# A change to a kernel

A Trainium2 kernel in Tile. Each change is traced through the code before it is run; then its result is given, and at the end why.

## The inputs

From the reference program:

~~~python
D_MODEL = 1024
BATCH = 1
SEQ = 256
DEPTH = 2
GRID_W = 64
CTX_LEN = 256
HEAD_DIM = 64
NA_HEADS = 8
NA_WIDTH = NA_HEADS * HEAD_DIM
NA_WIN_ROWS = 8
NA_WIN_COLS = 16
NA_QBLOCK_COLS = 16
NA_KBLOCK_COLS = 2 * NA_WIN_COLS
LRU_WIDTH = D_MODEL // 2
LRU_BLOCKS = 8
LRU_BLOCK = LRU_WIDTH // LRU_BLOCKS
LRU_CONV_W = 4
LRU_C = 8.0
MIX_WIDTH = NA_WIDTH + LRU_WIDTH
MIX_IN_WIDTH = 3 * NA_WIDTH + 2 * LRU_WIDTH
FNET_GROUPS = 4
N_EXPERTS = 16
N_EXPERT_GROUPS = 4
EXPERTS_PER_GROUP = N_EXPERTS // N_EXPERT_GROUPS
TOP_K = 2
D_FF_EXPERT = 512
N_EVEN_LAYERS = (DEPTH + 1) // 2
N_ODD_LAYERS = DEPTH // 2
RMS_EPS = 1e-6
MASK_VALUE = -1e30
kernel_name = "hybrid_na_rglru_fnet_grouped_moe"
~~~

The reference program's inputs, by name, type and shape:

~~~text
x: float32 [1, 256, 1024]
c: float32 [1, 1024]
ctx: float32 [1, 256, 1024]
c_ctx: float32 [1024]
ada_w: float32 [2, 1024, 6144]
ada_b: float32 [2, 6144]
norm_mix: float32 [2, 1024]
norm_ffn: float32 [2, 1024]
mix_w_in: float32 [1, 1024, 2560]
mix_w_out: float32 [1, 1024, 1024]
na_q_norm: float32 [1, 64]
na_k_norm: float32 [1, 64]
na_rpb: float32 [1, 8, 15, 31]
lru_conv_w: float32 [1, 4, 512]
lru_conv_b: float32 [1, 512]
lru_gate_r_w: float32 [1, 2, 8, 64, 64]
lru_gate_r_b: float32 [1, 2, 512]
lru_gate_i_w: float32 [1, 2, 8, 64, 64]
lru_gate_i_b: float32 [1, 2, 512]
lru_lambda: float32 [1, 2, 512]
fnet_w_out: float32 [1, 1024, 1024]
router_w: float32 [1024, 16]
router_bias: float32 [16]
moe_w_gate: float32 [2, 16, 1024, 512]
moe_w_up: float32 [2, 16, 1024, 512]
moe_w_down: float32 [2, 16, 512, 1024]
~~~

## The kernel

This version passes the check below. Parts that the changes do not touch are left out, as marked.

~~~python
from collections import deque
from contextlib import ExitStack, nullcontext
import concourse.bass as bass
import concourse.tile as tile
from concourse import mybir
from concourse._compat import with_exitstack
F32 = mybir.dt.float32
F32R = mybir.dt.float32r
BF16 = mybir.dt.bfloat16
I32 = mybir.dt.int32
AF = mybir.ActivationFunctionType
ALU = mybir.AluOpType
AX = mybir.AxisListType
D = 1024
T = 256
NH = 8
NE = 16
CAP = 64
EPS = 1e-6
NEG = 1e30
# ... lines 21 to 37 stand in the diff
W_V = ('01001010', '00001321', '22220000')
HALVES = (0, 512, 1024)
CUTS = (0, 256, 512, 768, 1024)
class Chunk:
    def __init__(self, stream, name, src, by_cols=False):
        self.stream = stream
        self.name = name
        self.by_cols = by_cols
        self.src = [src[i] for i in range(2)]
        self.n = src.shape[2]
# ... lines 48 to 51 left out
    def __getitem__(self, index):
        _, k, *cols = index
# ... lines 54 to 61 left out
    def used(self, k):
        if (k + 1) % self.n == 0:
            self.done(k // self.n)
    def keep(self, i):
        return self.stream.where.pop((self.name, i))[0]
class Stream:
    def __init__(self, nc, pool, n):
        self.nc = nc
        self.pool = pool
        self.free = deque(range(n))
        self.items = deque()
        self.where = {}
        self.chunks = {}
# ... lines 75 to 77 left out
    def add(self, items):
        for it in items:
            self.items.extend([(it, 0), (it, 1)] if isinstance(it, Chunk) else [it])
# ... lines 81 to 98 left out
    def get(self, name):
        return self.chunks[name]
# ... lines 101 to 127 left out
):
    nc = tc.nc
    ve, ac, te, gp = nc.vector, nc.scalar, nc.tensor, nc.gpsimd
    ENG = {"v": ve, "g": gp}
    const = ctx.enter_context(tc.tile_pool(name="const", bufs=1))
    slots = ctx.enter_context(tc.tile_pool(name="slots", bufs=1))
    data = ctx.enter_context(tc.tile_pool(name="data", bufs=1))
    tiny = ctx.enter_context(tc.tile_pool(name="tiny", bufs=1))
    ps = ctx.enter_context(tc.tile_pool(name="ps", bufs=4, space=bass.MemoryType.PSUM))
    def acc(name="acc"):
        return ps.tile([128, 512], F32, tag="acc", name=name)
    def wps(name="w"):
        return ps.tile([128, 512], F32, tag="w", name=name, bufs=3)
    def gps(name="g"):
        return ps.tile([128, 512], F32, tag="g", name=name, bufs=1)
    def buf(name, tag, size, bufs):
        return data.tile([128, size], F32, tag=tag, name=name, bufs=bufs)
    def t8k(name):
        return buf(name, "t8k", 2048, 2)
    def t4k(name):
        return buf(name, "t4k", 1024, 4)
    def t2k(name):
        return buf(name, "t2k", 520, 4)
    def t1k(name):
        return buf(name, "t1k", 256, 2)
    def a8(name, shape):
        return data.tile(shape, F32, tag="a8", name=name)
    def b8(name, shape):
        return data.tile(shape, F32, tag="b8", name=name)
    def tn(shape, name, dt=F32, bufs=1):
        return tiny.tile(shape, dt, tag=name, name=name, bufs=bufs)
    st = Stream(nc, slots, NSLOT)
    def ada_item(l, j):
        return st.chunk(("a", l, j), ada_w[l, j])
    def win_item(i):
        return st.chunk(("win", i), w_in[i])
    def exp_items(l):
        order = [(n, p) for p in range(NE // 2) for n in "gud"]
        if l == 1:
            order[-6:] = [(n, p) for ns in ("gu", "d") for p in (6, 7) for n in ns]
        r = []
        for n, p in order:
            pair = [st.chunk((n, l, e), {"g": moe_g, "u": moe_u, "d": moe_d}[n][l, e], n == "d")
                    for e in (2 * p, 2 * p + 1)]
            if (l, n, p) == (1, "d", 7):
# ... lines 173 to 180 stand in the diff
    smA = data.tile([94, 128], F32, tag="t1k", name="smA", bufs=2)
    smB = data.tile([96, 128], F32, tag="t1k", name="smB", bufs=2)
    cst = const.tile([128, 352], F32, name="cst")
    rw = const.tile([128, 8, 32], F32, name="rw")
    rb = const.tile([128, NE], F32, name="rb")
    nc.sync.dma_start(out=smA, in_=small[0:94, :])
    nc.sync.dma_start(out=smB, in_=small[94:190, :])
    nc.sync.dma_start(out=cst, in_=consts)
    ident = cst[:, 0:128]
    ones = cst[:, 128:256]
    iota1 = cst[:, 256:320]
    ties = cst[:, 320:336].rearrange("p (a b) -> p a b", a=4)
    pick = cst[:, 336:352]
    xt = data.tile([128, 2, D], F32, tag="x", name="xt")
    xc = b8("xc", [128, 2, D])
# ... lines 196 to 210 left out
    for tb in range(2):
        nc.sync.dma_start(out=xt[:, tb], in_=x_in[tb * 128:(tb + 1) * 128, :])
    for tb in range(2):
# ... lines 214 to 227 left out
    g_ffn = [cols[:, 32:40], cols[:, 40:48]]
# ... lines 229 to 235 left out
    ada_b = [cols[:, 94:142], cols[:, 142:190]]
    sc32 = const.tile([128, 8, 32], F32, name="sc32")
# ... lines 238 to 240 left out
    ve.tensor_scalar(qn8, qn, 0.125, None, op0=ALU.mult)
    eps = const.tile([128, 1], F32, name="eps")
    ve.memset(eps, EPS)
    junk = const.tile([128, 1], F32, name="junk")
    cnt = const.tile([128, 2, 128], BF16, name="cnt")
    before = t1k("before")[:, 0:128]
# ... lines 247 to 249 left out
    modc = [const.tile([128, 48], F32, name=f"modc{l}") for l in range(2)]
    modx = const.tile([128, 16], F32, name="modx")
    a_col = {}
    def table(f, dep):
        return ac.activation(junk, dep, f, scale=0.0, bias=eps)
    def ada_te(l, parts, with_ctx=False, ps_=gps, after=None, used=None, late=False):
        p = ps_("gv")
        m = 32 * len(parts)
        for k in range(8):
            for q, (W, c, _) in enumerate(parts):
                te.matmul(out=p[32 * q:32 * q + 32, 0:128], lhsT=sc32[:, k, :], rhs=W[:, k, c:c + 128],
                          start=(k == 0), stop=(k == 7))
            if used:
                used(k)
        r = t1k("gvr")
        with tc.issue_after(after.ins) if after else nullcontext():
            ac.activation(r[0:m, 0:128], p[0:m, 0:128], AF.Copy)
        def turn():
            te.transpose(p[:, 128:128 + m], r[0:m, 0:128], ident[0:m, 0:m])
            return finish
        def finish():
            q = 0
            while q < len(parts):
                o, n = parts[q][2], 1
                while q + n < len(parts) and parts[q + n][2] == o + n:
                    n += 1
                for first, dst in ((128, modc[l]), (129, modx))[:2 if with_ctx else 1]:
                    e = first + 32 * (q + n - 1) + 1
# ... lines 278 to 286 stand in the diff
            yield
        second = ada_te(l, [(W, q * 128, 4 * j + q) for q in range(4)], ps_=wps, used=W.used, late=True)
# ... lines 289 to 308 stand in the diff
        eng.tensor_tensor(dst_l, src, dst_h.bitcast(F32), op=ALU.subtract)
    def split_w(W, eng=gp):
        t = t4k("wp").bitcast(F32R)
        h, lo = t[:, 0:512], t[:, 512:1024]
        with tc.high_priority(PRI):
            split(h, W, lo, eng)
        return h, lo
    def mm3(p, lhs, rhs, start, stop):
        te.matmul(out=p, lhsT=lhs[0], rhs=rhs[0], start=start, stop=False)
        te.matmul(out=p, lhsT=lhs[0], rhs=rhs[1], start=False, stop=False)
        te.matmul(out=p, lhsT=lhs[1], rhs=rhs[0], start=False, stop=stop)
    def scale_col(name, mod, o, gain, s=slice(0, 8)):
        if name not in a_col:
            a_col[name] = const.tile([128, 8], F32, name=name)
        ve.scalar_tensor_tensor(a_col[name][:, s], mod[:, o + s.start:o + s.stop], 1.0, gain[:, s],
                                op0=ALU.add, op1=ALU.mult)
        return a_col[name]
    def gate_rows(l, o):
        dg = t4k("dg")
        dv = dg.rearrange("p (k c) -> p k c", k=8)
        gp.tensor_tensor(dv, ident[:, None, :].to_broadcast([128, 8, 128]),
                         modc[l][:, o:o + 8, None].to_broadcast([128, 8, 128]), op=ALU.mult)
        g = data.tile([128, D], F32, tag="gate", name="gate")
        for h in range(2):
            p = wps("gb")
            te.matmul(out=p, lhsT=ones, rhs=dg[:, h * 512:(h + 1) * 512], start=True, stop=True)
            ac.activation(g[:, h * 512:(h + 1) * 512], p, AF.Copy)
        return g
    def rms_scale(src, dst, tb):
        ss = tn([128, 1], "ss", bufs=2)
        jk = t2k("jk")[:, 0:512].bitcast(BF16)
        ac.activation(jk, src[:, tb], AF.Square, accum_out=ss)
        rs = tn([128, 1], "rs", bufs=2)
        ac.activation(rs, ss, AF.Sqrt, scale=1.0 / D, bias=eps)
        ve.reciprocal(rs, rs)
        return ve.tensor_scalar(dst[:, tb], src[:, tb], rs, None, op0=ALU.mult)
    class Task:
        def __init__(self, *gens):
            self.gens = deque(gens)
        def __call__(self, n=1):
            while n > 0 and self.gens:
                if next(self.gens[0], self) is self:
                    self.gens.popleft()
                else:
                    n -= 1
            return not self.gens
# ... lines 355 to 359 left out
        ac.activation(z, z, AF.Exp, scale=-1.0)
# ... lines 361 to 365 left out
        ve.tensor_scalar(den, z, 2.0, None, op0=ALU.add)
        ve.reciprocal(den, den)
        s1 = tn([128, 8], "sp3")
        ve.tensor_tensor(s1, z, den, op=ALU.mult)
        s2 = tn([128, 8], "sp4")
        ve.tensor_tensor(s2, s1, s1, op=ALU.mult)
# ... lines 372 to 376 left out
        ve.tensor_tensor(pl, pl, s1, op=ALU.mult)
        ve.scalar_tensor_tensor(pl, pl, 2.0, neg, op0=ALU.mult, op1=ALU.add)
        ve.tensor_scalar(spm8, pl, -8.0, None, op0=ALU.mult)
        ve.tensor_scalar(sp4, pl, 4.0, None, op0=ALU.mult)
# ... lines 381 to 383 left out
    xn = a8("xn", [128, 2, D])
    for tb in range(2):
        rms_scale(xt, xn, tb)
    for tb in range(2):
        rms_scale(xc, xc, tb)
    def transposed(k):
        p = wps("tp")
# ... lines 391 to 411 left out
    def channels(p, w, n, k):
        for b in range(4):
            c = slice(b * 128, (b + 1) * 128)
            first, last = (True, True) if n == 512 else (b % 2 == 0, b % 2 == 1)
            mm3(p[b], (w[0][:, c], w[1][:, c]), (hH[k][:, 0:n], hL[k][:, 0:n]), k == 0 and first, k == 7 and last)
    xp = [acc("xb") for _ in range(4)]
# ... lines 418 to 420 left out
    for u in range(len(units0) + 1):
        if u < len(units0):
            ks = units0[u]
            ada_first(ks)
            tp = {k: transposed(k) for k in ks}
# ... lines 426 to 430 left out
        if u:
            for k in units0[u - 1]:
                channels(xp, wx.pop(k), 512, k)
    s_bg = [a_s[0].keep(i) for i in range(2)]
    s_kq = [a_s[2].keep(i) for i in range(2)]
    bg = [st.tile(s, "bg") for s in s_bg]
    bias_t = [t[:, 0:1536].rearrange("p (h m c) -> p h m c", h=4, m=6) for t in bg]
    gw = [t[:, 1536:2048].rearrange("p (d b j) -> p d b j", d=2, b=4) for t in bg]
    for g in range(2):
        nc.sync.dma_start(out=gw[g], in_=gate_w[:, g])
    named = {"K": [win_item(WK)], "G": [win_item(WGB)], "V": [win_item(WV)],
             "B": [(bias_t[i], na_bias[:, 4 * i:4 * i + 4]) for i in range(2)],
             "o": [st.chunk(("wo", 1), w_out[1])], "p": [st.chunk(("wo", 0), w_out[0])]}
    ada = iter(ADA)
# ... lines 445 to 454 stand in the diff
            c.done(i)
    kT, qg = (st.tile(s, "kq") for s in s_kq)
    kr = [qg[:, 512 * t:512 * t + 512] for t in range(4)]
    kT = kT.rearrange("p (h t) -> p h t", h=4)
    qT = qg[:, 0:1024].rearrange("p (h t) -> p h t", h=4)
    gTf = qg[:, 1024:2048]
    gT = gTf.rearrange("p (b t) -> p b t", b=4)
    xcT = a8("xcT", [128, 4, 512])
    xvs = []
    for cb in range(4):
        xv = t2k("xb").rearrange("p (s t) -> p s t", s=2)
        gp.memset(xv[:, :, 0:2], 0.0)
        gp.memset(xv[:, :, 258:260], 0.0)
        ac.activation(xv[:, :, 2:258], xp[cb].rearrange("p (s t) -> p s t", s=2), AF.Copy)
        xvs.append(xv)
    def convolution():
        for cb in range(4):
# ... lines 472 to 493 left out
    def head_norm(ps_, dstT, gain):
        n = len(ps_)
        ss = tn([128, 4, 8], "hs", bufs=2)
# ... lines 497 to 514 left out
    yl = data.tile([128, D], F32, tag="gate", name="yl")
    yv = yl.rearrange("p (b t) -> p b t", b=4)
    class Recurrence:
        def __init__(self, d):
            self.d = d
        def gates(self):
# ... lines 521 to 525 left out
                    p = wps("gp")
# ... lines 527 to 532 left out
        def scan(self):
# ... lines 534 to 542 left out
            for cb in range(4):
# ... lines 544 to 546 left out
                ac.activation(R[:, cb], R[:, cb], AF.Sqrt)
                yield
            for cb in range(4):
                ve.scalar_tensor_tensor(A[:, cb], A[:, cb], 1.0, R[:, cb], op0=ALU.add, op1=ALU.mult)
                ve.tensor_scalar(R[:, cb], t2[cb][:, 0:512], -1.0, 1.0, op0=ALU.mult, op1=ALU.add)
                gp.tensor_tensor(I[:, cb], I[:, cb], A[:, cb], op=ALU.mult)
                yield
            for cb in range(4):
                h = A[:, cb]
                if d == 0:
                    ve.tensor_tensor_scan(h[:, 256:512], R[:, cb, 256:512], I[:, cb, 256:512], 0.0,
                                          op0=ALU.mult, op1=ALU.add)
                    ve.tensor_tensor_scan(yv[:, cb], R[:, cb, 0:256], I[:, cb, 0:256], h[:, 511:512],
                                          op0=ALU.mult, op1=ALU.add)
                else:
                    ve.tensor_tensor_scan(h[:, ::-1], R[:, cb, ::-1], I[:, cb, ::-1], 0.0, op0=ALU.mult, op1=ALU.add)
# ... lines 563 to 569 stand in the diff
    scan = [Task(r.scan()) for r in rec]
    side = Task(*[ada_step(*a) for a in ADA])
    qp = [acc("qp") for _ in range(2)]
    for n, _ in enumerate(gemm(st.get(("win", WQ)), lambda w, k: rows(qp, w, 2, k), EQ)):
        conv(1)
        side(int(W_Q[n]))
# ... lines 576 to 578 left out
    qr = [t2k("qr")[:, 0:512] for _ in range(2)]
    evacuate(qp, qr)
    side(1)
    kp = [acc("kp") for _ in range(4)]
    for n, _ in enumerate(gemm(st.get(("win", WK)), lambda w, k: rows(kp, w, 4, k), EK)):
        gates[0](int(W_K[1][n]))
        scan[0](int(W_K[2][n]))
# ... lines 586 to 592 left out
    for n, _ in enumerate(gemm(st.get(("win", WGB)), lambda w, k: channels(gbp, w, 256, k), EG)):
# ... lines 594 to 599 left out
    scan[0](99)
# ... lines 601 to 603 left out
    vp = [acc("vp") for _ in range(4)]
    for n, _ in enumerate(gemm(st.get(("win", WV)), lambda w, k: rows(vp, w, 4, k), EV)):
# ... lines 606 to 608 left out
        gates[1](int(W_V[2][n]))
        scan[1](int(W_V[1][n]))
        if n == 6:
            ac.activation(gTf, gTf, AF.Gelu_apprx_tanh)
        if n % 4 == 3:
# ... lines 614 to 620 stand in the diff
    catH = t8k("catH").bitcast(F32R).rearrange("p (b t) -> p b t", b=8)
    catL = t8k("catL").bitcast(F32R).rearrange("p (b t) -> p b t", b=8)
    def cat_rec():
        for b in range(4):
            gp.tensor_tensor(yv[:, b], gT[:, b], yv[:, b], op=ALU.mult)
            split(catH[:, 4 + b], yv[:, b], catL[:, 4 + b], gp)
            yield
    units = [(h + i, tb) for h in range(0, NH, 2) for tb in range(2) for i in range(2)]
    s_of, P_of, PT_of = {}, {}, {}
    def scores(us):
        for u in us:
            s_of[u] = wps("s")
# ... lines 633 to 638 left out
    def softmax(u):
        h, tb = units[u]
# ... lines 641 to 644 left out
        ve.tensor_reduce(mx, s, axis=AX.X, op=ALU.max, negate=True)
        P = t2k("P")[:, 0:512]
        sm = tn([128, 1], "sm", bufs=4)
        ac.activation(P, s, AF.Exp, bias=mx, accum_out=sm)
# ... lines 649 to 652 left out
        ve.tensor_scalar(P, P, sm, None, op0=ALU.mult)
    def probs_t(u):
        h, tb = units[u]
        if tb == 0:
            PT_of[h] = t4k("PT").rearrange("p (c t) -> p c t", c=4)
        P, _ = P_of.pop(u)
# ... lines 659 to 669 left out
    def attention():
        n = len(units)
        for u in range(n + 4):
            if u < n and u % 2 == 0:
                scores((u, u + 1))
            if u == n - 1:
                for s in s_kq:
                    st.give(s)
            if 0 <= u - 1 < n:
                softmax(u - 1)
                if u % 8 == 0:
                    st.give(s_bg[u // 8 - 1])
# ... lines 682 to 685 left out
            if u >= 4 and (u - 4) % 4 == 3:
                weighted(units[u - 4][0] - 1)
            yield
    def add_gated(p, gate, tb, c, eng=ve):
        n = c.stop - c.start
# ... lines 691 to 699 stand in the diff
            if h:
# ... lines 701 to 786 stand in the diff
            d = buf("cmp", "gva", 512, 1)[:, 0:128].rearrange("p (n a b) -> p n a b", a=4, b=4)[:, 0:n]
            ve.tensor_tensor(d, val[:, :, None, :].to_broadcast([128, n, 4, 4]),
                             val[:, :, :, None].to_broadcast([128, n, 4, 4]), op=ALU.subtract)
            ve.tensor_tensor(d, d, ties[:, None].to_broadcast([128, n, 4, 4]), op=ALU.is_gt)
            r = tn([128, n, 4], name)
            ve.reduce_sum(r.rearrange("p n c -> p (n c)"), d.rearrange("p n c i -> p (n c) i"), axis=AX.X)
# ... lines 793 to 795 left out
        top = tn([128, 8, 4], "top")
        ve.scalar_tensor_tensor(top, pe, 2.0, sv, op0=ALU.is_lt, op1=ALU.mult)
        gs = tn([128, 2, 4], "gs")
        ve.reduce_sum(gs.rearrange("p t g -> p (t g)"), top, axis=AX.X)
        pg = place(gs, 2, "pg")
        ing = tn([128, 8], "ing")
        ve.tensor_scalar(ing, pg.rearrange("p t g -> p (t g)"), 0.0, None, op0=ALU.is_equal)
        oh = tn([128, 2, NE], "oh", BF16)
        ve.scalar_tensor_tensor(oh.rearrange("p t (g e) -> p (t g) e", e=4), pe, 2.0,
                                ing[:, :, None].to_broadcast([128, 8, 4]), op0=ALU.is_lt, op1=ALU.mult)
        rk = wps("rk")
        te.matmul(out=rk[:, 0:32], lhsT=cnt[:, 0], rhs=oh.rearrange("p t e -> p (t e)"), start=True, stop=False)
# ... lines 808 to 837 stand in the diff
                    yield xg
# ... lines 839 to 869 stand in the diff
                for h in range(2):
                    for n, y in enumerate((yH, yL)):
                        te.matmul(out=yacc[tb * 2 + h], lhsT=ST[:, tb * 128:(tb + 1) * 128], rhs=y[:, h * 512:(h + 1) * 512],
                                  start=(p == 0 and n == 0), stop=(n == 1 and p == (6 if store else 7)))
        def finish(c, yH, yL, ST):
            n = c.stop - c.start
            w = wps("z")
            z = [w[:, tb * n:tb * n + n] for tb in range(2)]
            for tb in range(2):
                for i, y in enumerate((yH, yL)):
                    te.matmul(out=z[tb], lhsT=ST[:, tb * 128:(tb + 1) * 128], rhs=y[:, c], start=(i == 0), stop=(i == 1))
            for tb in range(2):
                add_gated(z[tb], gate, tb, c)
                (nc.sync, nc.scalar)[tb].dma_start(out=out[tb * 128:(tb + 1) * 128, c], in_=xt[:, tb, c])
        def up(p, xg):
            i0 = 2 * (p % 2)
            gu = [wps("g"), wps("u")]
            for n, q in zip("gu", gu):
                W = [st.get((n, l, 2 * p + i)) for i in range(2)]
# ... lines 889 to 897 left out
            w = gps("st")
# ... lines 899 to 906 left out
            w = gps("at")
# ... lines 908 to 912 left out
        def down(p, aT, gcol, ST, between=()):
            last = store and p == 7
            yH = t4k("yH").bitcast(F32R)
            yL = t4k("yL").bitcast(F32R)
            W = [st.get(("d", l, 2 * p + i)) for i in range(2)]
# ... lines 918 to 920 left out
            for n, c in enumerate(cs):
# ... lines 922 to 930 left out
                elif last:
                    finish(cs[n - 1], yH, yL, ST)
                if c.stop % 512 == 0:
                    for i in range(2):
                        W[i].done(c.start // 512)
            if last:
                finish(cs[-1], yH, yL, ST)
            return p, yH, yL, ST
        with tc.manual_schedule(engines={mybir.EngineType.PE}):
            for p in range(6 if store else 8):
                if p == 2:
                    scatter(*pend)
                    pend = None
# ... lines 944 to 954 stand in the diff
                    nxt = gather(p // 2 + 1)
                if p < 6 and not pend:
                    xg_ = next(nxt)
                act_t = transposed_act(u[1])
                if pend:
                    scatter(*pend, (1,))
                    if p < 6:
                        xg_ = next(nxt)
# ... lines 963 to 971 stand in the diff
                u6 = up(6, xg)
                scatter(*pend)
                t6 = transposed_act(u6[1])
                u7 = up(7, xg)
                t7 = []
                pend = down(6, t6, *u6[2:], between=[lambda: t7.append(transposed_act(u7[1]))])
                def others():
                    scatter(*pend)
                    for i in (0, 2, 1, 3):
                        add_gated(yacc[i], gate, i // 2, slice(i % 2 * 512, i % 2 * 512 + 512), gp)
# ... lines 982 to 984 left out
        return yacc, gate
    def overflow(l, ci, over, xh, xl, a2, b2, gate):
        n = nc.values_load(ci[0:1, 0:1], min_val=0, max_val=T)
        with tc.If(n > CAP):
            h2T = t8k("oh").rearrange("p (k t) -> p k t", k=8)
# ... lines 990 to 1001 left out
            for e in range(NE):
                for f in range(4):
                    fs = slice(f * 128, (f + 1) * 128)
                    p = wps("og")
                    for j, src in enumerate((moe_g, moe_u)):
                        W = t4k("ow").rearrange("p (k f) -> p k f", k=8)
                        for i in range(2):
                            nc.gpsimd.dma_start(out=W[:, 4 * i:4 * i + 4], in_=src[l, e, i, :, :, fs])
                        for k in range(8):
                            te.matmul(out=p[:, j * 256:(j + 1) * 256], lhsT=W[:, k], rhs=h2T[:, k], start=(k == 0), stop=(k == 7))
                    a = t1k("oa")
                    ac.activation(a, p[:, 0:256], AF.Silu)
                    ve.tensor_tensor(a, a, p[:, 256:512], op=ALU.mult)
                    for h in range(2):
                        c = slice(h * 512, (h + 1) * 512)
                        Wd = t2k("owd")[:, 0:512]
                        nc.gpsimd.dma_start(out=Wd, in_=moe_d[l, e, h, :, f])
                        for tb in range(2):
                            y = wps("oy")
                            te.matmul(out=y, lhsT=a[:, tb * 128:(tb + 1) * 128], rhs=Wd, start=True, stop=True)
# ... lines 1022 to 1055 stand in the diff
        for b in range(2):
            k = dict(start=(b == 0), stop=(b == 1))
            te.matmul(out=q3, lhsT=dt[:, b, 129:257], rhs=Yg[:, :, b, 129:256], **k)
            te.matmul(out=c3, lhsT=dt[:, b, 0:128], rhs=Yg[:, :, b, 0:129], **k)
            te.matmul(out=n3[0:32], lhsT=dt[:, b, 128:160], rhs=Yg[:, :, b, 0:129], **k)
        qs = t2k("qs")[:, 0:254].rearrange("p (g t) -> p g t", g=2)
        ac.activation(qs, q3, AF.Copy)
        fm = [t2k("fm")[:, 0:512].rearrange("p (g t) -> p g t", g=2) for _ in range(2)]
        for i, (first, second) in enumerate(((ALU.subtract, ALU.add), (ALU.add, ALU.subtract))):
            f = fm[i]
            ac.activation(f[:, :, 0:129:128], c3[:, :, 0:129:128], AF.Copy)
            ve.tensor_tensor(f[:, :, 1:128], c3[:, :, 1:128], qs, op=first)
            ve.tensor_tensor(f[:, :, 255:128:-1], c3[:, :, 1:128], qs, op=second)
# ... lines 1069 to 1081 stand in the diff
    import numpy as np
    f = np.float32
    r = {}
    r["x_in"] = np.asarray(x)[0]
    r["ctx_in"] = np.asarray(ctx)[0]
    r["ada_w"] = np.asarray(ada_w).reshape(2, 2, 4, 128, 12, 512).transpose(0, 4, 1, 3, 2, 5)
    r["w_in"] = np.asarray(mix_w_in)[0].reshape(2, 4, 128, 5, 512).transpose(3, 0, 2, 1, 4)
    r["w_out"] = np.asarray(mix_w_out)[0].reshape(2, 2, 2, 128, D).transpose(0, 1, 3, 2, 4)
    order = np.concatenate([np.arange(129), np.arange(255, 128, -1)])
    r["fnet_w"] = np.asarray(fnet_w_out)[0].reshape(4, 256, D)[:, order]
    r["fnet_w"] = r["fnet_w"].reshape(2, 2, 2, 128, D).transpose(0, 1, 3, 2, 4)
    r["moe_g"] = np.asarray(moe_w_gate).reshape(2, NE, 2, 4, 128, 512).transpose(0, 1, 2, 4, 3, 5)
    r["moe_u"] = np.asarray(moe_w_up).reshape(2, NE, 2, 4, 128, 512).transpose(0, 1, 2, 4, 3, 5)
    r["moe_d"] = np.asarray(moe_w_down).reshape(2, NE, 4, 128, 2, 512).transpose(0, 1, 4, 3, 2, 5)
    cc = np.stack([np.asarray(c)[0].reshape(8, 128), np.asarray(c_ctx).reshape(8, 128)], axis=1).reshape(16, 128)
# ... lines 1097 to 1122 left out
    cst = np.zeros((128, 352), f)
# ... lines 1124 to 1149 left out
~~~

## The check

Each version is built for the chip and then run in the instruction-level simulator with its race detector on. The run must end, and the outputs must be finite and agree with the reference within bounds. A version can fail by a data race, a semaphore race, a deadlock, NaN or inf, wrong values, a read of memory that it has not written, or a refusal by the build. The simulator fills memory that was never written with NaN and refuses most reads of bytes that still belong to an earlier tile. Tile gives a tile its slot at its first write; tiles of one tag take their slots in the order in which the code first writes them, while other ready work may be reordered; a deadlock over slots is found when the kernel is built. The race detector takes semaphore waits and drains, with what follows from them, as order. Queue order serves between TensorE's matmuls and transposes, except in the row-tile case below; on another engine it does not order a compute instruction's write after an earlier compute instruction's read, whatever the distance. It also counts as data races, when nothing orders them, two engines on one PSUM bank and 32-partition quadrant, reads included; two matmuls from different row tiles of one tiling mode into one bank and quadrant; and two Pool instructions in which different Q7 cores both read or both write the same 16 partitions, the cores being counted from each operand's start partition. A wait on an engine's compute instruction covers its earlier compute instructions. Most reads of SBUF or PSUM bytes last written under another tensor's name are refused, padding included.

## Change 1, to the kernel above

~~~diff
--- before.py
+++ after.py
@@ -21,17 +21,17 @@
 NSLOT = 16
 PRI = 50
 LOW = 60
-ADA = [(0, 4), (0, 5), (0, 6), (0, 7), (0, 8), (0, 9), (1, 0), (1, 2), (1, 1), (1, 3), (1, 6)]
-FILL0 = [[(0, 10), (0, 11)], [(1, 4), (1, 5)], []]
-FILL1 = [[(1, 10), (1, 11)], [], []]
-BESIDE = [(1, j) for j in (7, 8, 9)]
-ORDER = 'aaKaaBaGaaVaaapoa'
+ADA = [(0, 4), (0, 5), (0, 6), (0, 7), (0, 8), (0, 9), (1, 0), (1, 2), (1, 1), (1, 3), (1, 6), (1, 7), (1, 4)]
+FILL0 = [(0, 10), (0, 11), (1, 5)]
+FILL1 = [(1, 10), (1, 11)]
+BESIDE = [(1, 8), (1, 9)]
+ORDER = 'aaKaaBaGaaVaaaapoaa'
 EK = 'gvggvggv'
 EQ = 'gggggggg'
 EG = 'vgvgvgvg'
 EV = 'ggvggvgg'
 EO = 'ggvggvggvggvggvg'
-EF = 'vvggggvggvvggvgg'
+EF = 'gggvggvggvggvggv'
 W_Q = '11101010'
 W_K = ('00100010', '22220000', '00001222')
 W_G = ('00010000', '22221000')
@@ -173,8 +173,6 @@
                 r += [(c, a // 512, slice(a % 512, a % 512 + b - a)) for a, b in zip(CUTS, CUTS[1:]) for c in pair]
             else:
                 r += [(c, i) for i in range(2) for c in pair]
-            if l == 0 and n == "d" and p - 4 in range(len(BESIDE)):
-                r.append(ada_item(*BESIDE[p - 4]))
         return r
     WQ, WK, WV, WXB, WGB = range(5)
     s_h = [st.take() for _ in range(4)]
@@ -278,9 +276,6 @@
                     ve.tensor_tensor(dst[:, o:o + n], p[:, first + 32 * q:e:32], ada_b[l][:, o:o + n], op=ALU.add)
                 q += n
         return turn if late else turn()
-    def ada_pe(l, j, ps_=gps, after=None):
-        W = st.get(("a", l, j))
-        return ada_te(l, [(W, q * 128, 4 * j + q) for q in range(4)], ps_=ps_, after=after, used=W.used)
     def ada_step(l, j):
         W = st.get(("a", l, j))
         while not W.ready(1):
@@ -289,20 +284,39 @@
         yield
         second()()
         yield
-    def ada_inplace(l, j):
+    def ada_lanes(l, j):
         W = st.get(("a", l, j))
         r = W[:, 0]
         ve.tensor_scalar(r, r, sc32[:, 0, 0:1], None, op0=ALU.mult)
         for k in range(1, 8):
             ve.scalar_tensor_tensor(r, W[:, k], sc32[:, k, 0:1], r, op0=ALU.mult, op1=ALU.add)
+            yield
         W.done(1)
-        yield
+    def ada_sum(l, j):
+        W = st.get(("a", l, j))
         p = wps("gv")
         for q in range(4):
-            te.matmul(out=p[:, q:q + 1], lhsT=r[:, q * 128:(q + 1) * 128], rhs=ones[:, 0:1], start=True, stop=True)
+            te.matmul(out=p[:, q:q + 1], lhsT=W[:, 0, q * 128:(q + 1) * 128], rhs=ones[:, 0:1], start=True, stop=True)
         c4 = slice(4 * j, 4 * j + 4)
         ve.tensor_tensor(modc[l][:, c4], p[:, 0:4], ada_b[l][:, c4], op=ALU.add)
         W.done(0)
+    def ada_parts(l, j, p, stops=()):
+        W = st.get(("a", l, j))
+        for k in range(8):
+            for q in range(4):
+                te.matmul(out=p[32 * q:32 * q + 32, 0:128], lhsT=sc32[:, k, :], rhs=W[:, k, q * 128:(q + 1) * 128],
+                          start=(k == 0), stop=(k == 7))
+            W.used(k)
+            if k in stops:
+                yield
+        yield
+        r = t1k("gvr")
+        ac.activation(r[:, 0:128], p[:, 0:128], AF.Copy)
+        yield
+        te.transpose(p[:, 128:256], r[:, 0:128], ident)
+        yield
+        c4 = slice(4 * j, 4 * j + 4)
+        ve.tensor_tensor(modc[l][:, c4], p[:, 128:256:32], ada_b[l][:, c4], op=ALU.add)
         yield
     def split(dst_h, src, dst_l, eng):
         ac.activation(dst_h, src, AF.Copy)
@@ -445,10 +459,10 @@
     for c in ORDER:
         st.add(named[c] if c in named else [ada_item(*next(ada))])
     st.add([(rw, router_w), (rb, router_b[None, :].to_broadcast([128, NE]))])
-    st.add([ada_item(*a) for n in FILL0 for a in n])
+    st.add([ada_item(*a) for a in (FILL0[2], *FILL0[:2])])
     st.add(exp_items(0))
     st.add([st.chunk(("fw", h), fnet_w[h]) for h in range(2)])
-    st.add([ada_item(*a) for n in FILL1 for a in n])
+    st.add([ada_item(*a) for a in BESIDE + FILL1])
     st.add(exp_items(1))
     for c in (a_s[1], a_s[3], Wx):
         for i in range(2):
@@ -563,7 +577,8 @@
                     ve.tensor_tensor(yv[:, cb], yv[:, cb], h[:, 0:256], op=ALU.add)
                 yield
     by_hand = ExitStack()
-    by_hand.enter_context(tc.manual_schedule(engines={mybir.EngineType.PE}))
+    by_hand.enter_context(tc.manual_schedule(engines={te.engine}))
+    engines = {te.engine, ve.engine, ac.engine, gp.engine}
     conv = Task(convolution())
     rec = [Recurrence(d) for d in range(2)]
     gates = [Task(r.gates()) for r in rec]
@@ -614,7 +629,8 @@
             st.give(s_h[n // 4])
             st.give(s_h[2 + n // 4])
     hq(99)
-    scan[1](99)
+    by_hand.close()
+    by_hand.enter_context(tc.manual_schedule(engines=engines))
     v = a8("v", [128, 4, 512])
     for t in range(4):
         ac.activation(v[:, t], vp[t], AF.Copy)
@@ -691,9 +707,7 @@
         m = t2k("gm")
         ve.tensor_tensor(m[:, 0:n], p, gate[:, c], op=ALU.mult)
         eng.tensor_tensor(xt[:, tb, c], xt[:, tb, c], m[:, 0:n], op=ALU.add)
-    def project(srcH, srcL, W, order, on):
-        p = [acc("mix") for _ in range(4)]
-        steps = [(k, h) for k in order for h in range(2)]
+    def project(srcH, srcL, W, steps, on, last):
         def piece(i):
             k, h = steps[i]
             r = split_w(W(k // 4)[:, k % 4, h * 512:(h + 1) * 512], ENG[on[i]])
@@ -701,86 +715,131 @@
                 W(k // 4).used(k % 4)
             return r
         w = {i: piece(i) for i in range(2)}
-        for i, (k, h) in enumerate(steps):
+        yield
+        p = {}
+        for _, h in steps:
+            for tb in range(2):
+                if (h, tb) not in p:
+                    p[h, tb] = acc("mix")
+        for i in range(16):
             if i + 2 < 16:
                 w[i + 2] = piece(i + 2)
-            if i < 14:
+            for n in () if i in range(16 - last, 15) else range(16 - last, 16) if i == 15 else (i,):
+                k, h = steps[n]
                 for tb in range(2):
                     c = slice(tb * 128, (tb + 1) * 128)
-                    mm3(p[tb * 2 + h], (srcH[:, k, c], srcL[:, k, c]), w[i], i < 2, False)
-            elif i == 15:
-                for tb in range(2):
-                    c = slice(tb * 128, (tb + 1) * 128)
-                    for h in range(2):
-                        mm3(p[tb * 2 + h], (srcH[:, k, c], srcL[:, k, c]), w[14 + h], False, True)
+                    mm3(p[h, tb], (srcH[:, k, c], srcL[:, k, c]), w[n], k == steps[0][0], k == steps[-1][0])
             yield p
     att = Task(attention())
     cat = Task(cat_rec())
-    mix = project(catH, catL, lambda h: st.get(("wo", h)), (4, 5, 6, 7, 0, 1, 2, 3), EO)
+    mix = project(catH, catL, lambda h: st.get(("wo", h)), [(k, h) for k in (4, 5, 6, 7, 0, 1, 2, 3) for h in range(2)], EO, 2)
     for u in range(20):
         att()
-        if u < 6:
+        if u < 10:
             side(1)
-        if 2 <= u < 6:
+        scan[1](3 if u < 3 else 0)
+        if 3 <= u < 7:
             cat()
         if u >= 6:
-            mp = next(mix)
+            next(mix)
     side(99)
     att(99)
-    gate = gate_rows(0, 16)
-    for mp in mix:
-        pass
-    by_hand.close()
-    def normed(p4, gate, into=None):
-        xn = t8k("xn").rearrange("p (t c) -> p t c", t=2) if into is None else into
-        table(AF.Sqrt, p4[0][:, 0:1])
+    def warm(n, rhs=cst):
+        p = gps("warm")
+        for _ in range(n):
+            te.matmul(out=p[:, 0:352], lhsT=ones, rhs=rhs, start=True, stop=True)
+    ss = tn([128, 2, 2], "ssq")
+    def add_part(p, gate, h, tb):
+        c = slice(h * 512, (h + 1) * 512)
+        add_gated(p[h, tb], gate, tb, c)
+        jk = t2k("jk")[:, 0:256].bitcast(BF16)
+        ac.activation(jk, xt[:, tb, c], AF.Square, accum_out=ss[:, h, tb:tb + 1])
+    def rms(r, e0, tb):
+        ac.activation(r[:, tb:tb + 1], ss[:, 1, tb:tb + 1], AF.Sqrt, scale=1.0 / D, bias=e0[:, tb:tb + 1])
+    def first_half():
+        e0 = tn([128, 2], "e0", bufs=2)
+        ve.tensor_scalar(e0, ss[:, 0], 1.0 / D, EPS, op0=ALU.mult, op1=ALU.add)
+        return e0
+    def router_weights(l):
+        a2 = scale_col(f"a2_{l}", modc[l], 32, g_ffn[l])
+        w2 = rw[:, :, 16:32]
+        ve.tensor_tensor(w2, rw[:, :, 0:16], a2[:, :, None].to_broadcast([128, 8, 16]), op=ALU.mult)
+        bw = t2k("bw")[:, 0:128]
+        ve.tensor_tensor(bw.rearrange("p (k e) -> p k e", k=8), rw[:, :, 0:16],
+                         modc[l][:, 24:32, None].to_broadcast([128, 8, 16]), op=ALU.mult)
+        cp = gps("cp")
+        te.matmul(out=cp[:, 0:128], lhsT=ones, rhs=bw, start=True, stop=True)
+        crow = tn([128, NE], "crow")
+        ve.reduce_sum(crow, cp[:, 0:128].rearrange("p (k e) -> p e k", k=8), axis=AX.X)
+        return a2, crow
+    class Logits:
+        def __init__(self):
+            self.xT = t8k("xT").rearrange("p (k t) -> p k t", k=8)
+            self.p = {}
+        def turn(self, h, tb):
+            for kk in (2 * h, 2 * h + 1):
+                if tb == 0:
+                    self.p[kk] = wps("tp")
+                for i in range(2):
+                    k = 2 * kk + i
+                    te.transpose(self.p[kk][:, (2 * i + tb) * 128:(2 * i + tb + 1) * 128], xt[:, tb, k * 128:(k + 1) * 128], ident)
+        def copy(self, kk, eng):
+            pv = self.p[kk].rearrange("p (k t) -> p k t", k=2)
+            if eng is ac:
+                ac.activation(self.xT[:, 2 * kk:2 * kk + 2], pv, AF.Copy)
+            else:
+                eng.tensor_copy(self.xT[:, 2 * kk:2 * kk + 2], pv)
+        def products(self, h):
+            if h == 0:
+                self.lv = acc("lg")[:, 0:32].rearrange("p (t e) -> p t e", t=2)
+            for k in range(4 * h, 4 * h + 4):
+                for tb in range(2):
+                    te.matmul(out=self.lv[:, tb], lhsT=self.xT[:, k, tb * 128:(tb + 1) * 128], rhs=rw[:, k, 16:32],
+                              start=(k == 0 and tb == 0), stop=(k == 7 and tb == 1))
+    def moe(l, p4, gate, lg, a2, crow, store):
+        b2 = modc[l][:, 24:32]
+        fills = (FILL0, FILL1)[l]
+        third = ada_parts(*fills[2], gps("gv"), (2, 5)) if len(fills) > 2 else iter(())
+        r = tn([128, 2], "rr", bufs=2)
+        add_part(p4, gate, 1, 0)
+        e0 = first_half()
+        rms(r, e0, 0)
+        if l == 0:
+            lg.turn(0, 0)
+            lg.turn(0, 1)
+            lg.copy(0, ac)
+            lg.copy(1, ac)
+        next(third, 0)
+        lg.products(0)
+        lg.turn(1, 0)
+        next(third, 0)
+        add_part(p4, gate, 1, 1)
+        rms(r, e0, 1)
+        lg.turn(1, 1)
+        lg.copy(2, ve)
+        lg.copy(3, ac)
+        ve.reciprocal(r, r)
+        table(AF.Sigmoid, eps)
+        next(third, 0)
+        lg.products(1)
+        pieces = [ada_parts(*a, wps("gv")) for a in fills[:2]]
+        for f in pieces:
+            next(f)
+        sc = tn([128, 2, NE], "sc")
         for tb in range(2):
-            for h in range(2):
-                add_gated(p4[tb * 2 + h], gate, tb, slice(h * 512, (h + 1) * 512))
-            last = rms_scale(xt, xn, tb)
-        return xn, last
-    def moe(l, xn, store):
-        a2 = scale_col(f"a2_{l}", modc[l], 32, g_ffn[l])
-        b2 = modc[l][:, 24:32]
-        pre = table(AF.Sigmoid, xn[:, 1, 0:1])
-        fins = fill(l, 0, pre)
-        h2T = t8k("h2T").rearrange("p (k t) -> p k t", k=8)
-        for kk in range(4):
-            p = wps("tp")
-            for i in range(4):
-                k = 2 * kk + i // 2
-                at = te.transpose(p[:, i * 128:(i + 1) * 128], xn[:, i % 2, k * 128:(k + 1) * 128], ident)
-            for i in range(2):
-                k = 2 * kk + i
-                pv = p[:, i * 256:(i + 1) * 256]
-                if i:
-                    ve.tensor_scalar(h2T[:, k], pv, a2[:, k:k + 1], b2[:, k:k + 1], op0=ALU.mult, op1=ALU.add)
-                else:
-                    ac.activation(h2T[:, k], pv, AF.Identity, scale=a2[:, k:k + 1], bias=b2[:, k:k + 1])
-        for f in fins:
-            f()
-        lg = wps("lg")
-        last = ac.activation(junk, h2T[:, 6, 0:1], AF.Sigmoid, scale=0.0, bias=eps)
-        for k in range(8):
-            q = slice(32 * (k % 4), 32 * (k % 4) + 32)
-            at = te.matmul(out=lg[q, 0:T], lhsT=rw[:, k, :], rhs=h2T[:, k, :], start=(k < 4), stop=(k >= 4))
-        lr = t1k("lr")
-        ve.tensor_copy(lr, lg[:, 0:T])
-        lv = lg[:, T:T + 32].rearrange("p (t e) -> p t e", t=2)
-        for tb in range(2):
-            at = te.matmul(out=lv[:, tb], lhsT=lr[:, tb * 128:(tb + 1) * 128], rhs=pick, start=True, stop=True)
-        sc = tn([128, 2, NE], "sc")
-        ac.activation(sc, lv, AF.Sigmoid)
-        pre = table(AF.Silu, sc[:, 0, 0:1])
-        with tc.issue_after(at.ins):
-            fins = fill(l, 1, pre)
+            ve.scalar_tensor_tensor(sc[:, tb], lg.lv[:, tb], r[:, tb:tb + 1], crow, op0=ALU.mult, op1=ALU.add)
+        ac.activation(sc, sc, AF.Sigmoid)
         xh = b8("xh", [128, 2, D]).bitcast(F32R)
         xl = a8("xl", [128, 2, D]).bitcast(F32R)
-        with tc.issue_after(last.ins):
-            for tb in range(2):
-                ac.activation(xh[:, tb], xn[:, tb], AF.Copy)
         for tb in range(2):
-            gp.tensor_tensor(xl[:, tb], xn[:, tb], xh[:, tb].bitcast(F32), op=ALU.subtract)
+            ac.activation(xh[:, tb], xt[:, tb], AF.Copy, scale=r[:, tb:tb + 1])
+            for f in (third, pieces[0]) if tb == 0 else (pieces[1],):
+                next(f, 0)
+        table(AF.Silu, eps)
+        def low(h, tb):
+            c = slice(h * 512, (h + 1) * 512)
+            ve.scalar_tensor_tensor(xl[:, tb, c], xt[:, tb, c], r[:, tb:tb + 1], xh[:, tb, c].bitcast(F32),
+                                    op0=ALU.mult, op1=ALU.subtract)
         sel = tn([128, 2, NE], "sel")
         ve.tensor_tensor(sel, sc, rb[:, None, :].to_broadcast([128, 2, NE]), op=ALU.add)
         def place(val, n, name):
@@ -808,30 +867,67 @@
         te.matmul(out=rk[:, 16:32], lhsT=cnt[:, 1], rhs=oh[:, 0], start=False, stop=True)
         te.matmul(out=rk[:, 32:48], lhsT=cnt[:, 1], rhs=oh[:, 0], start=True, stop=False)
         te.matmul(out=rk[:, 32:48], lhsT=cnt[:, 1], rhs=oh[:, 1], start=False, stop=True)
+        for f in (third, *pieces, third):
+            next(f, 0)
+        warm(2)
+        low(0, 0)
+        rank = tn([128, 2, NE], "rank")
+        ve.scalar_tensor_tensor(rank, rk[:, 0:32].rearrange("p (t e) -> p t e", t=2), 1.0, oh, op0=ALU.add, op1=ALU.mult)
+        def rows_of(e, n):
+            S = t2k("S")[:, 0:512].bitcast(F32R)
+            s4 = S.rearrange("p (t e c) -> p t e c", t=2, e=n)
+            ve.tensor_tensor(s4, iota1[:, None, None, :].to_broadcast([128, 2, n, 64]),
+                             rank[:, :, e:e + n, None].to_broadcast([128, 2, n, 64]), op=ALU.is_equal)
+            return S
+        def modulate_rows(xg, p, kk):
+            for i in range(2):
+                k = 2 * kk + i
+                pv = p[:, i * 256:(i + 1) * 256]
+                if i:
+                    ve.tensor_scalar(xg[:, k], pv, a2[:, k:k + 1], b2[:, k:k + 1], op0=ALU.mult, op1=ALU.add)
+                else:
+                    ac.activation(xg[:, k], pv, AF.Identity, scale=a2[:, k:k + 1], bias=b2[:, k:k + 1])
+        sg_of = {}
+        def gated_rows(b, S):
+            SG = buf("SG", "gva", 512, 1)
+            gp.tensor_tensor(SG.rearrange("p (t e c) -> p t e c", t=2, e=4),
+                             S.rearrange("p (t e c) -> p t e c", t=2, e=4).bitcast(F32),
+                             gates[:, :, 4 * b:4 * b + 4, None].to_broadcast([128, 2, 4, 64]), op=ALU.mult)
+            sg_of[b] = SG
+        S = rows_of(0, 4)
+        xg = t8k("xg").rearrange("p (k c) -> p k c", k=8)
+        xp = [acc("xg") for _ in range(4)]
+        for n, xx in enumerate((xh, xl)):
+            for kk in range(4):
+                if n and kk % 2 == 0:
+                    for tb in range(2):
+                        if kk + tb:
+                            low(kk // 2, tb)
+                for i in range(2):
+                    k = 2 * kk + i
+                    for tb in range(2):
+                        te.matmul(out=xp[kk][:, i * 256:(i + 1) * 256], lhsT=xx[:, tb, k * 128:(k + 1) * 128],
+                                  rhs=S[:, tb * 256:(tb + 1) * 256], start=(n + i + tb == 0), stop=(n + i + tb == 3))
+                if n:
+                    modulate_rows(xg, xp[kk], kk)
+        for f in (third, *pieces):
+            next(f, 0)
         gates = tn([128, 2, NE], "gates")
         ve.tensor_tensor(gates, sc, oh, op=ALU.mult)
         sg = tn([128, 2], "sg")
         ve.reduce_sum(sg, gates, axis=AX.X)
         ve.reciprocal(sg, sg)
         ve.tensor_tensor(gates, gates, sg[:, :, None].to_broadcast([128, 2, NE]), op=ALU.mult)
-        rank = tn([128, 2, NE], "rank")
-        ve.scalar_tensor_tensor(rank, rk[:, 0:32].rearrange("p (t e) -> p t e", t=2), 1.0, oh, op0=ALU.add, op1=ALU.mult)
         cm = tn([128, 1], "cm")
         ve.reduce_max(cm, rk[:, 32:48], axis=AX.X)
         ci = tn([128, 1], "ci", I32)
         ve.tensor_copy(ci, cm)
         over = tn([128, 2, NE], "over")
-        at = ve.scalar_tensor_tensor(over, rank, float(CAP), gates, op0=ALU.is_gt, op1=ALU.mult)
-        with tc.issue_after(at.ins):
-            for f in fins:
-                f()
-        sg_of = {}
+        ve.scalar_tensor_tensor(over, rank, float(CAP), gates, op0=ALU.is_gt, op1=ALU.mult)
+        gated_rows(0, S)
+        by_hand.close()
         def gather(b):
-            e = 4 * b
-            S = t2k("S")[:, 0:512].bitcast(F32R)
-            s4 = S.rearrange("p (t e c) -> p t e c", t=2, e=4)
-            ve.tensor_tensor(s4, iota1[:, None, None, :].to_broadcast([128, 2, 4, 64]),
-                             rank[:, :, e:e + 4, None].to_broadcast([128, 2, 4, 64]), op=ALU.is_equal)
+            S = rows_of(4 * b, 4)
             xg = t8k("xg").rearrange("p (k c) -> p k c", k=8)
             for kk in range(4):
                 if kk == 2:
@@ -839,31 +935,16 @@
                 p = wps("xg")
                 for i in range(2):
                     k = 2 * kk + i
-                    n = 0
-                    for xx in (xh, xl):
+                    for n, xx in enumerate((xh, xl)):
                         for tb in range(2):
-                            at_xg[0] = te.matmul(out=p[:, i * 256:(i + 1) * 256], lhsT=xx[:, tb, k * 128:(k + 1) * 128],
-                                                 rhs=S[:, tb * 256:(tb + 1) * 256], start=(n == 0), stop=(n == 3))
-                            n += 1
-                for i in range(2):
-                    k = 2 * kk + i
-                    pv = p[:, i * 256:(i + 1) * 256]
-                    if i:
-                        ve.tensor_scalar(xg[:, k], pv, a2[:, k:k + 1], b2[:, k:k + 1], op0=ALU.mult, op1=ALU.add)
-                    else:
-                        ac.activation(xg[:, k], pv, AF.Identity, scale=a2[:, k:k + 1], bias=b2[:, k:k + 1])
-            SG = buf("SG", "gva", 512, 1)
-            gp.tensor_tensor(SG.rearrange("p (t e c) -> p t e c", t=2, e=4), s4.bitcast(F32),
-                             gates[:, :, e:e + 4, None].to_broadcast([128, 2, 4, 64]), op=ALU.mult)
-            sg_of[b] = SG
+                            te.matmul(out=p[:, i * 256:(i + 1) * 256], lhsT=xx[:, tb, k * 128:(k + 1) * 128],
+                                      rhs=S[:, tb * 256:(tb + 1) * 256], start=(n + tb == 0), stop=(n + tb == 2))
+                modulate_rows(xg, p, kk)
+            gated_rows(b, S)
             yield xg
         def half(i):
             return slice(64 * i, 64 * i + 64)
         yacc = [acc("ya") for _ in range(4)]
-        at_xg = [None]
-        xg = [*gather(0)][-1]
-        with tc.issue_after(at_xg[0].ins):
-            fins = fill(l, 2)
         pend = None
         def scatter(p, yH, yL, ST, tbs=(0, 1)):
             for tb in tbs:
@@ -944,11 +1025,6 @@
                     gate = gate_rows(l, 40)
                     overflow(l, ci, over, xh, xl, a2, b2, gate)
                 u = up(p, xg)
-                if l == 0 and p - 5 in range(len(BESIDE)):
-                    next(beside)
-                if p == 0:
-                    for f in fins:
-                        f()
                 if pend:
                     scatter(*pend, (0,))
                 if p < 6 and p % 2 == 0:
@@ -963,9 +1039,6 @@
                 if p == 5 and l == 0:
                     load_dft()
                 pend = down(u[0], act_t, *u[2:])
-                if l == 0 and p - 4 in range(len(BESIDE)):
-                    beside = ada_inplace(*BESIDE[p - 4])
-                    next(beside)
                 if p % 2 == 1 and p < 7:
                     xg = xg_
             if store:
@@ -1022,34 +1095,57 @@
                             m = t2k("om")[:, 0:512]
                             ve.scalar_tensor_tensor(m, y, over[:, tb, e:e + 1], gate[:, c], op0=ALU.mult, op1=ALU.mult)
                             ve.tensor_tensor(xt[:, tb, c], xt[:, tb, c], m, op=ALU.add)
-    def fill(l, n, after=None):
-        return [ada_pe(*a, ps_=(gps, wps)[i], after=after) for i, a in enumerate((FILL0, FILL1)[l][n])]
     def load_dft():
         dts.append(t2k("dft")[:, 0:514].rearrange("p (t c) -> p t c", t=2))
         st.items.appendleft((dts[0], dft))
         st.pump()
     dts = []
-    xn, _ = normed(mp, gate)
-    yacc, gate = moe(0, xn, False)
-    xn, last = normed(yacc, gate, a8("xn", [128, 2, D]))
-    dt = dts[0]
+    a2, crow = router_weights(0)
+    gate = gate_rows(0, 16)
+    for mp in mix:
+        pass
+    table(AF.Sqrt, eps)
+    for tb in range(2):
+        add_part(mp, gate, 0, tb)
+    yacc, gate = moe(0, mp, gate, Logits(), a2, crow, False)
+    by_hand.enter_context(tc.manual_schedule(engines=engines))
     a1 = scale_col("a1_1", modc[1], 8, g_mix[1])
     b16 = const.tile([128, 8], F32, name="b16")
     ve.tensor_scalar(b16, modc[1][:, 0:8], 16.0, None, op0=ALU.mult)
+    table(AF.Sqrt, eps)
+    dt = dts[0]
+    dr = t2k("dr")[:, 0:514].rearrange("p (t c) -> p t c", t=2)
+    r = tn([128, 2], "rr", bufs=2)
+    yp = {(h, tb): yacc[tb * 2 + h] for tb in range(2) for h in range(2)}
+    for tb in range(2):
+        add_part(yp, gate, 0, tb)
+    add_part(yp, gate, 1, 0)
+    warm(6, xt[:, 1, 0:352])
+    e0 = first_half()
+    rms(r, e0, 0)
+    add_part(yp, gate, 1, 1)
+    warm(4, xt[:, 0, 512:864])
+    rms(r, e0, 1)
+    for tb in range(2):
+        ve.reciprocal(r[:, tb:tb + 1], r[:, tb:tb + 1])
+        ve.tensor_scalar(dr[:, tb], dt[:, tb], r[:, tb:tb + 1], None, op0=ALU.mult)
+    beside = Task(*[ada_lanes(*a) for a in BESIDE])
+    mix = project(fH := b8("fH", [128, 8, T]).bitcast(F32R), fL := a8("fL", [128, 8, T]).bitcast(F32R),
+                  lambda h: st.get(("fw", h)), [(k, h) for b in (0, 4) for h in range(2) for k in range(b, b + 4)], EF, 1)
     Y = t8k("Y").rearrange("p (k c) -> p k c", k=8)
     for cb in range(8):
         p = wps("f1")
         for tb in range(2):
-            te.matmul(out=p[:, 0:257], lhsT=xn[:, tb, cb * 128:(cb + 1) * 128], rhs=dt[:, tb], start=(tb == 0), stop=(tb == 1))
+            te.matmul(out=p[:, 0:257], lhsT=xt[:, tb, cb * 128:(cb + 1) * 128], rhs=dr[:, tb], start=(tb == 0), stop=(tb == 1))
         y = Y[:, cb]
         ve.tensor_scalar(y[:, 0:129], p[:, 0:129], a1[:, cb:cb + 1], None, op0=ALU.mult)
+        ac.activation(y[:, 129:256], p[:, 130:257], AF.Copy, scale=a1[:, cb:cb + 1])
         ve.tensor_tensor(y[:, 0:1], y[:, 0:1], b16[:, cb:cb + 1], op=ALU.add)
-        ac.activation(y[:, 129:256], p[:, 130:257], AF.Copy, scale=a1[:, cb:cb + 1])
-    fH = b8("fH", [128, 8, T]).bitcast(F32R)
-    fL = a8("fL", [128, 8, T]).bitcast(F32R)
-    for gp2 in range(2):
-        Yg = Y[:, 4 * gp2:4 * gp2 + 4].rearrange("p (g b) c -> p g b c", g=2)
-        pc, pn, pq = acc("pc"), acc("pn"), acc("pq")
+        if cb > 4:
+            beside(1)
+    def group(n):
+        Yg = Y[:, 4 * n:4 * n + 4].rearrange("p (g b) c -> p g b c", g=2)
+        pc, pn, pq = acc("pc"), gps("pn"), acc("pq")
         c3 = pc[:, 0:258].rearrange("p (g t) -> p g t", g=2)
         n3 = pn[:, 0:258].rearrange("p (g t) -> p g t", g=2)
         q3 = pq[:, 0:254].rearrange("p (g t) -> p g t", g=2)
@@ -1069,13 +1165,30 @@
             if i:
                 ac.activation(f[0:1, :, 0:129], n3[0:1], AF.Copy)
                 ac.activation(f[0:1, :, 255:128:-1], n3[0:1, :, 1:128], AF.Copy)
-            fh, fl = (z.rearrange("p (g m) t -> p g m t", m=2)[:, 2 * gp2:2 * gp2 + 2, i] for z in (fH, fL))
+        for i, f in enumerate(fm):
+            fh, fl = (z.rearrange("p (g m) t -> p g m t", m=2)[:, 2 * n:2 * n + 2, i] for z in (fH, fL))
             split(fh, f, fl, ve)
+    group(0)
+    group(1)
+    next(mix)
     gate = gate_rows(1, 16)
-    for mp in project(fH, fL, lambda h: st.get(("fw", h)), range(8), EF):
-        pass
-    xn, _ = normed(mp, gate)
-    moe(1, xn, True)
+    lg = Logits()
+    for n, mp in enumerate(mix):
+        beside(1)
+        if n in (10, 11):
+            ada_sum(*BESIDE[n - 10])
+        if n == 11:
+            table(AF.Sqrt, eps)
+            for tb in range(2):
+                add_part(mp, gate, 0, tb)
+        if n == 12:
+            a2, crow = router_weights(1)
+        if n == 13:
+            lg.turn(0, 0)
+            lg.turn(0, 1)
+            lg.copy(0, ac)
+            lg.copy(1, ac)
+    moe(1, mp, gate, lg, a2, crow, True)
 def lay_out(x, c, ctx, c_ctx, ada_w, ada_b, norm_mix, norm_ffn, mix_w_in, mix_w_out, na_q_norm, na_k_norm, na_rpb,
             lru_conv_w, lru_conv_b, lru_gate_r_w, lru_gate_r_b, lru_gate_i_w, lru_gate_i_b, lru_lambda,
             fnet_w_out, router_w, router_bias, moe_w_gate, moe_w_up, moe_w_down):
~~~

### Trace

1. The diff, in order.
 - Tables: ADA grows to 13 entries, FILL0/FILL1 are flattened, BESIDE, ORDER and EF change.
 - `exp_items` drops the BESIDE chunks; the stream adds them after `fw`.
 - `ada_pe` goes; `ada_lanes`, `ada_sum` and `ada_parts` arrive (tags `w`, `g`, `t1k`).
 - Manual schedule covers four engines after V; `scan[1]` moves into attention.
 - `project` becomes a primed generator with a dict of `acc` tiles.
 - New: `warm`, `add_part`, `rms`, `router_weights`, `Logits`; `moe` is rewritten.
 - Layer 1: `dr`, `beside`, `group` (`pn` in `g`), `mix` loop.

2. Tables. ORDER holds a's 2+2+1+2+4+2 = 13, equal to ADA, so `next(ada)` never runs out. EF counts 3+1+4·3 = 16 letters, matching 16 pieces. `st.add([(rw, router_w), ...])` follows the last `a` items and takes no slot. Consuming (1,4) in `side(99)` implies that it was queued, and rw stands directly behind it. `router_weights(0)` comes after `side(99)`, which supports rw being loaded first; the pump lines are left out.

3. Coverage of modc. `router_weights(0)` reads columns 24:40 of layer 0, j 6 to 9, all in ADA. `gate_rows(0,40)` reads j 10, 11, in FILL0[0:2]. Layer 1: a1_1 reads j 2, 3 and b16 reads j 0, 1; `gate_rows(1,16)` reads j 4 (ADA) and 5 (FILL0[2]). `router_weights(1)` reads j 6, 7 (ADA) and 8, 9 (BESIDE). The last gate uses j 10, 11 in FILL1. Each is written earlier in the code, provided the generators are driven far enough.

4. Driving `third`: yields at k=2, k=5, loop end, copy, transpose, add: six. The calls are three before `products(1)`, one at tb 0, then two in `(third, *pieces, third)`. The sixth performs the add, so `warm(2)` can take the single `g` bank. Pieces yield four times: loop end, copy, transpose, and the add in `for f in (third, *pieces)`. All complete. In layer 1 `third` is `iter(())`, guarded by defaults.

5. Does tag `t1k` (2 buffers) deadlock with three `gvr` tiles? ScalarE order: third's copy, piece 0's copy, piece 1's copy. The last waits for third's transpose on TensorE. TensorE reaches that transpose after the rk matmuls, which need `oh` from VectorE, which needs `sc` from the Sigmoid issued earlier. Nothing there needs piece 1's copy, and its own transpose comes third in the loop. The printed chain has no cycle.

6. `acc` banks. `project` holds four. In layer 0, h 0 is consumed by `add_part` before `moe`, so `acc("lg")` finds a bank. The four `xp` tiles take p[0,1], p[1,0], p[1,1] and lg; each has its last read (`add_part(...,1,1)`, the `sc` op) earlier in the code. `ya` follows `modulate_rows`. Layer 1: `pc`, `pq` twice is four, consumed before `project`'s first matmul. No excess.

7. `w` banks (3). Turns (0,*) take two, turns (1,*) two more with the first two freed by ScalarE copies; then two `gv`, then `rk`, held until `reduce_max`. No other `w` is opened in that span, since xp is in `acc`.

8. PSUM bits. `lv` starts only at k 0, tb 0; the Trainium skill's page "PSUM — Partial Sum Buffer" says first_mm clears the whole bank over the quadrants written, so tb 1 finds clear bits and overwrites, then both accumulate. xp: the start at n=i=tb=0 clears; the i=1 half overwrites, and n=1 adds to both. In `gather` each i starts after the other's group has ended. Values hold.

9. `project`. Layer 0, last=2: i=14 is skipped and i=15 runs n 14, 15, start at k 4, stop at k 3. Layer 1 steps: 0-3 (h0,k0-3), 4-7 (h1), 8-11 (h0,k4-7), 12-15 (h1). At n=11, i=11 finishes h 0, and `add_part(mp, gate, 0, tb)` reads complete sums. The other half ends at 15, before `moe`. Lookahead keeps three `wp` tiles of four, and `dg` fits as the fourth.

10. `beside`: two generators of 7 yields. Calls: cb 5, 6, 7 give 3; n 0..10 give 11, total 14. `ada_sum` (1,8) at n=10 follows its seventh; (1,9) at n=11 follows the fourteenth, and the n=11 call runs `W.done(1)`. `router_weights(1)` at n=12 is after both sums. Row 0 of W stays until `done(0)`.

11. Norm algebra. `e0` = ss0/D + EPS, then sqrt(ss1/D + e0), reciprocal: the full mean square. Logits become r·(xt·(rw·a2)) + Σ b2·rw, which is what the old h2T product gave. `rw[:, :, 16:32]` is rewritten from 0:16 each layer. xh = rounded xt·r and xl is the remainder; `low(0,*)` precedes k 0-3, `low(1,*)` k 4-7. `dr` scales token rows by r, equivalent to scaling xt.

12. `scan[1]` moved. W_V[1] sums to 7, then 3 per trip for u 0..2 makes 16. `scan[0]` likewise gets 7 in W_K[2] and apparently 9 from W_G[1], with printed groups 4+4+4 plus an unseen part. If that part has four yields, the scan ends at u=2, and `cat()` starts at u=3 on finished yv. catH/catL need t8k slots first at u=3. Four t2 tiles fill t2k, but group 3 releases t2[0] and t2[1] at u=0, before softmax asks for P at u=1. Lines 534-542 are left out, so the count is supported but not proved.

13. Could fixed orders on all engines deadlock in attention? At even u, `scores` opens two `w` banks while s of u-1 awaits softmax, and `side` may hold one. The third waits only for softmax(u-1), which needs no later TensorE work. The bank choice of `probs_t` and `weighted` (659-669) is left out; nothing printed closes a cycle.

14. Tags t8k, a8, b8: xT after catH, xg after catL; xh over older b8, xl over v, fH/fL after layer 0's xh/xl, each past its last reader in program order. `v` over xcT needs the remaining scan steps not to read xcT; the printed ones read R, I, A, t2. `warm` reads written cst or xt. GpSimd gets no PSUM operand: the new gp work is `SG` and splits, all SBUF.

15. Weighing. No printed line gives a fault. The riskiest new arrangement is the third `gvr` tile under fixed ScalarE order, closed by `for f in (third, *pieces, third)` after rk matmuls independent of it. The residue is a slot cycle in attention or an unfinished scan, both behind unseen lines. A pass is the forecast.

Verdict before the run: it passes the check (chance of passing: 76 in 100).

### Result

The version passed the check. It also gave the right result on a Trainium2 chip.

## Why change 1 passed

A near version deadlocked:

~~~text
DeadlockException: Deadlock detected!
Tile slot9_2744 (needed by I-2745, InstDMACopy from kernel.py::95) is waiting for a slot of tag 'slot9' (without tag= or offset=, a tile's tag is its name) of pool 'slots' (bufs=1); all of that tag's slots are held by slot9_2040.
Tile slot1_2746 (needed by I-2747, InstDMACopy from kernel.py::95) is waiting for a slot of tag 'slot1' (without tag= or offset=, a tile's tag is its name) of pool 'slots' (bufs=1); all of that tag's slots are held by slot1_2047.
[cut]
~~~

From that version to this one:

~~~diff
--- before.py
+++ after.py
@@ -868,5 +868,5 @@
         te.matmul(out=rk[:, 32:48], lhsT=cnt[:, 1], rhs=oh[:, 0], start=True, stop=False)
         te.matmul(out=rk[:, 32:48], lhsT=cnt[:, 1], rhs=oh[:, 1], start=False, stop=True)
-        for f in (third, *pieces):
+        for f in (third, *pieces, third):
             next(f, 0)
         warm(2)
~~~

It could most easily have broken at the single bank of tag `g`. In layer 0, `third` is `ada_parts(*fills[2], gps("gv"), (2, 5))`. It yields six times: at k=2, at k=5, at loop end, after the copy, after the transpose and after the add that last reads `p`. Three calls precede `lg.products(1)` and one stands at tb 0. `for f in (third, *pieces, third)` makes the fifth (transpose) and the sixth (add), so the bank's last reader is queued before `warm(2)` asks for it.

With `(third, *pieces)` the add moves to the later loop, after the gather. `warm`'s first matmul then waits for the bank. The add sits behind `modulate_rows` in VectorE's manual order. Those operations need the `xp` matmuls, which follow `warm` in TensorE's order, so the cycle closes.

The message names only weight DMAs waiting for `slot9` and `slot1`. These are likely downstream: the stalled engines never reach the readers that would free those slots. The `g` tile is not named in the printed part. The one-line difference ties the deadlock to it. Layer 1 has `iter(())` and is not exposed. The rule comes from the code: `bufs=1` plus fixed engine orders.

The trace in hindsight. The forecast was right. Step 4 decided it: six yields, 3+1+2 calls, and "The sixth performs the add, so `warm(2)` can take the single `g` bank". The near version's deadlock agrees with that.

Step 15 is false in its ranking. "The riskiest new arrangement is the third `gvr` tile", closed by that loop, does not fit. The near version keeps the same `gvr` copies and transposes, and the loop's second `third` serves the `g` bank.

The other counts recompute: 13 `a` items, 16 letters in EF, 14 `beside` calls, 7+9 scan calls.

Step 2 (pump order), step 12 (unseen scan yields) and step 13 (`probs_t`, `weighted`) rested on left-out lines. The pass settles their doubts for this version.

To carry over. When generators are advanced by hand under a manual schedule, count the yields up to the last reader of each single-buffer tile. Check that this reader is issued before the next tile of that tag is written, on every engine whose order is fixed.
